# A change to a kernel

A Trainium2 kernel in raw Bass. Each change is traced through the code before it is run; then its result is given, and at the end why.

## The inputs

From the reference program:

~~~python
D_MODEL = 1024
BATCH = 1
SEQ = 128
DEPTH = 2
DEC_BATCH = 1
DEC_SEQ = 512
PAST_LEN = 128
GRID_W = 64
HEAD_DIM = 64
A_HEADS = 6
A_KV = 2
A_GRP = A_HEADS // A_KV
C_HEADS = 6
C_KV = 2
C_GRP = C_HEADS // C_KV
B_GROUPS = 4
B_GROUP_CH = 64
B_WIDTH = B_GROUPS * B_GROUP_CH
A_Q = A_HEADS * HEAD_DIM
A_KVW = A_KV * HEAD_DIM
C_Q = C_HEADS * HEAD_DIM
C_KVW = C_KV * HEAD_DIM
N_BRANCH = 3
WINDOW = 128
BLOCK = 128
CHUNK = 128
N_EXPERTS = 16
EXPERT_FF = 1024
CAP_FACTOR = 2
ROPE_THETA = 10000.0
ROPE_FREQS = HEAD_DIM // 4
EPS = 1e-6
SPLIT_SIZES = (A_Q, A_KVW, A_KVW, B_WIDTH, B_WIDTH, C_Q, C_KVW, C_KVW, N_BRANCH * D_MODEL)
SPLIT_IDX = tuple(int(i) for i in np.cumsum(SPLIT_SIZES)[:-1])
IN_WIDTH = sum(SPLIT_SIZES)
kernel_name = 'hybrid_diffusion_prefix_step'
_drawn_inputs = setup_inputs
def setup_inputs(seed: int = 0) -> dict:
    key = jax.random.key(seed)
    ks = iter(jax.random.split(key, 40))
    def nrm(shape, scale=1.0):
        return jax.random.normal(next(ks), shape, jnp.float32) * scale
    def gain(shape):
        return 1.0 + nrm(shape, 0.02)
    D, E, F = D_MODEL, N_EXPERTS, EXPERT_FF
    return {
        'x_prompt': nrm((BATCH, SEQ, D)),
        'x_sample': nrm((DEC_BATCH, DEC_SEQ, D)),
        'cache_a_k': nrm((DEC_BATCH, DEPTH, PAST_LEN, A_KV, HEAD_DIM)),
        'cache_a_v': nrm((DEC_BATCH, DEPTH, PAST_LEN, A_KV, HEAD_DIM)),
        'cache_c_k': nrm((DEC_BATCH, DEPTH, PAST_LEN, C_KV, HEAD_DIM)),
        'cache_c_v': nrm((DEC_BATCH, DEPTH, PAST_LEN, C_KV, HEAD_DIM)),
        'c': nrm((DEC_BATCH, D)),
        'c_ctx': nrm((D,)),
        'norm1_g': gain((DEPTH, D)),
        'w_mod': nrm((DEPTH, D, 6 * D), 0.5 * D ** -0.5),
        'b_mod': nrm((DEPTH, 6 * D), 0.01),
        'w_in': nrm((DEPTH, D, IN_WIDTH), D ** -0.5),
        'a_q_norm': gain((DEPTH, HEAD_DIM)),
        'a_k_norm': gain((DEPTH, HEAD_DIM)),
        'a_sink': nrm((DEPTH, A_HEADS), 0.5),
        'b_v_norm': gain((DEPTH, B_WIDTH)),
        'b_ws': nrm((DEPTH, B_GROUPS, CHUNK, CHUNK), CHUNK ** -0.5),
        'b_bs': gain((DEPTH, B_GROUPS, CHUNK)),
        'c_q_norm': gain((DEPTH, HEAD_DIM)),
        'c_k_norm': gain((DEPTH, HEAD_DIM)),
        'w_a_o': nrm((DEPTH, A_Q, D), A_Q ** -0.5),
        'w_b_o': nrm((DEPTH, B_WIDTH, D), B_WIDTH ** -0.5),
        'w_c_o': nrm((DEPTH, C_Q, D), C_Q ** -0.5),
        'w_out': nrm((DEPTH, D, D), D ** -0.5),
        'norm2_g': gain((DEPTH, D)),
        'w_router': nrm((DEPTH, D, E), D ** -0.5),
        'b_router': nrm((DEPTH, E), 0.01),
        'w_gate': nrm((DEPTH, E, D, F), D ** -0.5),
        'w_up': nrm((DEPTH, E, D, F), D ** -0.5),
        'w_down': nrm((DEPTH, E, F, D), F ** -0.5),
    }
def setup_inputs(seed=0):
    import zlib
    import numpy as np
    out = dict(_drawn_inputs(seed))
    spreads = {}
    factors = {'cache_a_k': 5.161,
     'cache_a_v': 4.39,
     'cache_c_k': 7.808,
     'cache_c_v': 7.114,
     'norm1_g': 2.931,
     'b_mod': 3.751,
     'a_q_norm': 8.0,
     'a_k_norm': 2.729,
     'a_sink': 8.0,
     'b_v_norm': 8.0,
     'b_bs': 8.0,
     'c_q_norm': 8.0,
     'c_k_norm': 2.906,
     'norm2_g': 6.106,
     'b_router': 8.0}
    for name, (base, spread) in spreads.items():
        noise = np.random.default_rng([zlib.crc32(name.encode()), seed]).standard_normal(out[name].shape)
        drawn = base * np.exp(spread * noise) if base else spread * noise
        out[name] = jnp.asarray(drawn.astype(out[name].dtype))
    for name, factor in factors.items():
        out[name] = (out[name] * factor).astype(out[name].dtype)
    return out
~~~

## The kernel

This version passes the check below. Parts that the changes do not touch are left out, as marked.

~~~python
from contextlib import ExitStack
import concourse.bass as bass
from concourse import mybir
D = 1024
KB = D // 128
NS = 4
NT = NS + 1
DEPTH = 2
HD = 64
QKV = 1792
AQ, AK, AV, BU, BV, CQ, CK, CV = 0, 384, 512, 640, 896, 1152, 1536, 1664
MOD1, MOD2 = 4, 8
# ... lines 13 to 16 left out
E = 16
PAIRS = E // 2
CS, CP = 64, 16
CE = CS + CP
UB = 4
UNITS_E = 2 * 6 * E
# ... lines 23 to 33 left out
PRE = [([(("first", c), (c + 1) % 3) for c in range(3)] if l == 0 else []) + MIXER + (NEXT if l + 1 < DEPTH else [])
# ... lines 35 to 113 left out
def build(nc, A, outs, scratch):
    f32 = mybir.dt.float32
    u32 = mybir.dt.uint32
# ... lines 117 to 121 left out
    x_out = [xs_d] * (DEPTH - 1) + [y_all]
    ctx = ExitStack()
    with ctx:
        def sb(name, shape, dt=f32):
            return ctx.enter_context(nc.sbuf_tensor(name, shape, dt))
        def sem(name):
            return ctx.enter_context(nc.semaphore(name))
# ... lines 129 to 131 left out
        ring = sb("ring", [128, RING, KB, 512])
        with ExitStack() as place:
            HTL = place.enter_context(nc.sbuf_tensor("HTL", [128, NT, KB, 128], f32r))
        X = sb("X", [128, NT * D])
        EP = sb("EP", [128, 4 * 640])
        x = X[:, :].rearrange("p (t d) -> p t d", t=NT)
        prob = EP[:, 0:1280].rearrange("p (b n) -> p b n", b=2)
        probT = EP[:, 1280:2560].rearrange("p (b n) -> p b n", b=2)
        sqa = EP[:, 0:NT * 512].rearrange("p (t n) -> p t n", t=NT)
        sqv = EP[:, 0:NT * 256].rearrange("p (t n) -> p t n", t=NT)
        hm = EP[:, 0:2 * D].rearrange("p (b n) -> p b n", b=2)
        upd = EP[:, 0:256]
        junk2 = EP[:, 1024:2048]
        eo = EP[:, 0:2 * D].rearrange("p (b d) -> p b d", b=2)
        aff = EP[:, 0:NT * E].rearrange("p (t e) -> p t e", t=NT)
        slots = EP[0:48, 128:384].rearrange("p (a n) -> p a n", a=2)
        topv = EP[0:48, 640:704]
        slotT = EP[:, 704:800].rearrange("p (a e) -> p a e", a=2)
        rmax = EP[:, 832:837]
        rsum = EP[:, 840:845]
        rrec = EP[:, 848:853]
        affT = EP[0:48, 1024:1536]
        affT2 = EP[0:48, 1536:2048]
        ident = sb("ident", [128, 128])
        mask = sb("mask", [128, 2, 128])
        rope = sb("rope", [128, 2, NT, HD])
        gain = sb("gain", [128, 2, 2, HD])
        vgain = sb("vgain", [128, 256])
        wsT = sb("wsT", [128, 4, 128])
        cacheV = sb("cacheV", [128, 2, 128])
        condT = sb("condT", [128, KB, 32])
        fold = sb("fold", [128, 32])
        mcol1 = sb("mcol1", [128, DEPTH, 3 * KB])
        modraw = sb("modraw", [128, 4 * KB])
        modcol = sb("modcol", [128, 2, KB, 2])
        bs = sb("bs", [128, 4])
        sink = sb("sink", [128, 6])
        nsink = sb("nsink", [128, 6])
        brt = sb("brt", [128, E])
# ... lines 171 to 176 stand in the diff
        st100 = sb("st100", [128, NT, 20])
        rs100 = sb("rs100", [128, NT, 20])
        mx = sb("mx", [128, 2, 2])
        nm = sb("nm", [128, 2, 2])
        eb = sb("eb", [128, 2, 2])
        sm = sb("sm", [128, 2, 2])
        es = sb("es", [128, 2, 2])
        den = sb("den", [128, 2])
        rden = sb("rden", [128, 2, 2])
        identr = sb("identr", [128, 128], f32r)
        maskr = sb("maskr", [128, 2, 128], f32r)
        with ExitStack() as first:
            def sa(name, shape, dt=f32, scope=first):
                return scope.enter_context(nc.sbuf_tensor(name, shape, dt))
            with ExitStack() as rounded:
                HTH = sa("HTH", [128, NT, KB, 128], f32r, rounded)
            HT = sa("HT", [128, NT, KB, 128])
            WH = sa("WH", [128, 2, KB, 256], f32r)
            Y = sa("Y", [128, NT * QKV])
            SC = sa("SC", [128, 4096])
            QK = sa("QK", [128, 8 * 640 + 2 * 768])
        with ExitStack() as second:
            def sm_(name, shape, dt=f32):
                return second.enter_context(nc.sbuf_tensor(name, shape, dt))
            w_hi = sm_("w_hi", [128, UB, 4, 512], f32r)
            w_lo = sm_("w_lo", [128, UB, 4, 512], f32r)
            xT = sm_("xT", [128, 2, KB, CE], f32r)
            hT = sm_("hT", [128, 2, KB, CE], f32r)
            xg = sm_("xg", [128, 2, D])
            hh = sm_("hh", [128, D])
            sil = sm_("sil", [128, 2, 512])
            g2bc = sm_("g2bc", [128, D])
        gate_s = SC[:, 0:512].rearrange("p (b n) -> p b n", b=2)
        gated = SC[:, 512:768]
        U = SC[:, 1536:4096]
        modpart2 = U[:, 0:512]
        brow = U[0:2, 512:1536].rearrange("p (b n) -> p b n", b=2)
        nrow2 = U[0:2, 1536:2560].rearrange("p (b n) -> p b n", b=2)
        rope_tmp = (EP[:, 1280:1792], U[:, 0:512])
# ... lines 216 to 277 left out
        hq_done = sem("hq_done")
        hq_free = [sem(f"hq_free{b}") for b in range(2)]
        ss_ready = sem("ss_ready")
        ms_ready = sem("ms_ready")
        sd_ready = sem("sd_ready")
        ROOTS = 2 * NT + 2
        xn_ready = sem("xn_ready")
        modcol_ready = sem("modcol_ready")
        ht_hi = sem("ht_hi")
        ht_lo = sem("ht_lo")
        mt_hi = sem("mt_hi")
        wa_hi = sem("wa_hi")
        wa_lo = sem("wa_lo")
        gelu_ready = sem("gelu_ready")
        sq_ready = sem("sq_ready")
        sq_used = sem("sq_used")
        rs_ready = sem("rs_ready")
        gained = sem("gained")
        qk_ready = sem("qk_ready")
        vg_ready = sem("vg_ready")
        v_ready = sem("v_ready")
        s_done = sem("s_done")
        bank_shared = sem("bank_shared")
        nm_ready = sem("nm_ready")
        e_ready = sem("e_ready")
        es_ready = sem("es_ready")
        pt_done = sem("pt_done")
        pt_evac = [sem(f"pt_evac{b}") for b in range(2)]
        p_ready = sem("p_ready")
        raw_ready = sem("raw_ready")
        pv_done = sem("pv_done")
        o_evac = sem("o_evac")
        merged_ready = sem("merged_ready")
        x_ready = sem("x_ready")
        rt_done = sem("rt_done")
        lg_ready = sem("lg_ready")
        pe_ready = sem("pe_ready")
        aff_ready = sem("aff_ready")
        afft_done = sem("afft_done")
# ... lines 317 to 322 stand in the diff
        mq_done = sem("mq_done")
        mq_hi = sem("mq_hi")
        mq_free = [sem(f"mq_free{b}") for b in range(2)]
        hi_ready = sem("hi_ready")
        lo_ready = sem("lo_ready")
        unit_used = sem("unit_used")
        sil_ready = sem("sil_ready")
# ... lines 330 to 336 stand in the diff
        def settle(engine, i):
            engine.sem_inc(waited[i], 1)
        def expert_src(l, c, e, h):
            w = (A["w_gate"], A["w_up"], A["w_gate"], A["w_up"], A["w_down"], A["w_down"])[c]
            n = (0, 0, 1, 1, 0, 1)[c]
            return w[l, e].rearrange("(k p) n -> p k n", p=128)[:, 4 * h:4 * h + 4, 512 * n:512 * n + 512]
        def chunk_src(l, c):
            kind, i = c
            k0, k1 = 0, KB
            if kind == "first":
                w, lo, n = A["w_mod"], 512 * i, 512
            elif kind == "next":
                l, w, lo, n = l + 1, A["w_mod"], 512 * i, 512
            elif kind == "mod":
                w, lo, n = A["w_mod"], 512 * (MOD1 + i), 512
            elif kind == "qkv":
                w, lo = A["w_in"], 512 * i
                n = min(512, QKV - lo)
            elif kind == "gate":
                w, lo, n = A["w_in"], QKV + D * STAGES[i // 2] + 512 * (i % 2), 512
            elif kind == "o":
                br = STAGES[i]
                w, lo, n, k0, k1 = A["w_o"], 0, D, BRANCH[br][0], BRANCH[br][-1] + 1
            else:
                w, lo, n = A["w_out"], 512 * i, 512
            return w[l].rearrange("(k p) n -> p k n", p=128)[:, k0:k1, lo:lo + n]
        def slot_as(l, c, k, n, buf=ring):
            return buf[:, SLOT[l][c]].rearrange("p k n -> p (k n)")[:, 0:k * n].rearrange("p (k n) -> p k n", k=k)
        def unit_cols(l, u, buf):
            c, h = unit_chunk(u)
            return slot_as(l, c, KB, chunk_src(l, c).shape[2], buf)[:, :, 256 * h:256 * h + 256]
        def arrived(engine, l, c):
            engine.wait_ge(ring_ready[SLOT[l][c]], 16 * (LOADED[l][SLOT[l][c]] + TURN[l][c] + 1))
        def qkv_out(copy, p):
            g = 2 * p
            (u, t), b = qkv_group(g), QBANK[p % 3]
            if g + 1 == QG:
                return copy(y[:, t, 256 * u:256 * u + 256], ps[:, b, 0:256])
            v, s = qkv_group(g + 1)
# ... lines 376 to 384 left out
        def raw_of(j, b, first, s):
            if first and b == 0:
# ... lines 387 to 391 left out
        def _(sp):
            sp.dma_start(condrow[0:KB], A["c"][0].rearrange("(k p) -> k p", p=128)).then_inc(cond_in, 16)
            sp.dma_start(condrow[KB:2 * KB], A["c_ctx"].rearrange("(k p) -> k p", p=128)).then_inc(cond_in, 16)
            for l in range(DEPTH):
                def released(c):
                    kind, i = c
                    if kind == "first":
# ... lines 399 to 411 left out
                for c, slot in PRE[l]:
                    if BEFORE[l][c] is not None:
# ... lines 414 to 420 left out
                    if c == ("first", 2):
                        sp.dma_start(HT_chunk, chunk_src(l, ("first", 3))).then_inc(first3_in, 16)
# ... lines 423 to 435 left out
                with sp.Fori(1, E) as e:
                    for c in range(FFC):
                        expert_chunk(6 * e - 2 + c, (c + 1) % RING, e if c < 4 else e - 1, c)
                for c in (4, 5):
                    expert_chunk(6 * E - 6 + c, (c + 6 * E - 6) % RING, E - 1, c)
        @block.gpsimd
        def _(pool):
# ... lines 443 to 453 left out
            for l in range(DEPTH):
# ... lines 455 to 458 left out
                def load_params(l):
                    par(gain.rearrange("p a b d -> p (a b d)"), A["qk_gain"][bass.ds(l, 1)].to_broadcast([128, 4 * HD]))
                    par(vgain[:, :], A["b_v_norm"][bass.ds(l, 1)].to_broadcast([128, 256]))
                    par(sink[:, :], A["a_sink"][bass.ds(l, 1)].to_broadcast([128, 6]))
                    par(brt[:, :], A["b_router"][bass.ds(l, 1)].to_broadcast([128, E]))
# ... lines 464 to 472 left out
                def load_bias(i):
                    pool.dma_start(brow[:, i % 2], A["b_mod"][bass.ds(l, 1), 2 * D + 512 * i:2 * D + 512 * i + 512]
                                   .to_broadcast([2, 512])).then_inc(bias_in[i % 2], 16)
                def store_row(i):
                    pool.wait_ge(mrow_ready, l * MOD2 + i + 1)
                    settle(pool, 2)
                    a = (0, 2, 3, 1)[i // 2]
                    pool.dma_start(g_d[:, a, 512 * (i % 2):512 * (i % 2) + 512], brow[:, i % 2]).then_inc(g_saved, 16)
                    if i + 2 < MOD2:
                        pool.wait_ge(g_saved, 16 * (l * MOD2 + i + 1))
                        settle(pool, 2)
                        load_bias(i + 2)
                def gain_qk(br, t):
# ... lines 486 to 488 left out
                    for i, (lo, n) in enumerate(((0, 6), (384, 2))):
                        yh = y[:, t, base + lo:base + lo + 64 * n].rearrange("p (h d) -> p h d", h=n)
                        pool.tensor_tensor(yh, yh, gain[:, br, i:i + 1].to_broadcast([128, n, HD]), ALU.mult
                                           ).then_inc(gained, 1)
                def save_kv(br):
                    pool.wait_ge(qk_ready, l * 2 * NT + NT * (br + 1))
                    settle(pool, 2)
# ... lines 496 to 500 left out
                for i in range(2):
                    pool.dma_start(nrow2[:, i], A["norm2_g"][bass.ds(l, 1), 512 * i:512 * i + 512].to_broadcast([2, 512])
# ... lines 503 to 518 left out
                for t in range(NT):
# ... lines 520 to 523 left out
                    pool.tensor_tensor(v, v, vgain[:, :], ALU.mult).then_inc(vg_ready, 1)
                    pool.wait_ge(vg_ready, l * NT + t + 1)
                    vh = v.rearrange("p (h d) -> p h d", h=4)
                    pool.tensor_tensor(vh, vh, rs100[:, t, 16:20, None].to_broadcast([128, 4, HD]), ALU.mult
                                       ).then_inc(v_ready, 1)
                save_kv(1)
                pool.wait_ge(g_saved, 16 * MOD2 * (l + 1))
                pool.wait_ge(side_done, l * NSIDE + SIDE["kc", NT - 1] + 1)
                settle(pool, 2)
                for s in range(2):
                    pool.dma_start(g1bc[:, s], g_d[s, 0:1, :].to_broadcast([128, D])).then_inc(g1_ready, 16)
                pool.wait_ge(x_saved, 32)
                for t in range(NT):
                    pool.wait_ge(hq_done, l * HQ + H_M + 2 * t + 2)
                    settle(pool, 2)
                    pool.dma_start(x1[:, t], xs_d[128 * t:128 * t + 128].rearrange("p (a c) -> p a c", a=2)
                                   ).then_inc(x_back[t], 16)
                pool.wait_ge(side_done, (l + 1) * NSIDE)
                settle(pool, 2)
                for a in range(2):
                    for s in range(2):
                        pool.dma_start(modbc[:, a, s], g_d[s, 2 + a:3 + a, :].to_broadcast([128, D])).then_inc(mb_ready, 16)
                for t in range(NT):
                    pool.wait_ge(x_ready, l * WU * NT + wo_group(WU - 1, t) + 1)
                    settle(pool, 2)
                    pool.dma_start(x_out[l][128 * t:128 * t + 128].rearrange("p (a c) -> p a c", a=2), x1[:, t]).then_inc(x1_saved, 16)
                    pool.wait_ge(xn_ready, l * 2 * NT + NT + t + 1)
                    settle(pool, 2)
                    pool.dma_start(xn_d[128 * t:128 * t + 128, :], xn[:, t % 2]).then_inc(xn_saved[t % 2], 16)
                for b, n in ((0, NT - NT // 2), (1, NT // 2)):
                    pool.wait_ge(xn_saved[b], l * (16 * n) + 16 * n)
                pool.wait_ge(rt_done, l + 1)
                settle(pool, 2)
                pool.wait_ge(x1_saved, l * (16 * NT) + 16 * NT)
                for b in range(2):
                    pool.wait_ge(kv_saved[b], 32 * (l + 1))
                pool.sem_inc(moe_init, 2)
                pool.wait_ge(idx_ready, l + 1)
                settle(pool, 2)
                def gather(e):
                    pool.wait_ge(xt_done, l * E + e + 1)
                    settle(pool, 2)
                    pool.indirect_dma_start(xg[0:CE, e % 2], None, xn_d,
                                            bass.IndirectOffsetOnAxis(ap=idx[0:CE, e:e + 1], axis=0)
                                            ).then_inc(xg_ready[e % 2], 16)
# ... lines 569 to 588 stand in the diff
            pe.wait_ge(const_ready, 3)
            pe.wait_ge(cond_silu, 1)
            nc.tensor.transpose(ps[:, 7, 0:16], condrow, ident[0:16, 0:16]).then_inc(cond_done, 1)
            pe.wait_ge(cond_ready, 1)
            def transposes(bank, srcs, done):
                for i, s in enumerate(srcs):
                    last = nc.tensor.transpose(ps[:, bank, 128 * i:128 * i + 128], s, ident[:, :])
                last.then_inc(done, 1)
            for l in range(DEPTH):
                def side(kind, i):
                    pe.wait_ge(side_free, l * NSIDE + SIDE[kind, i] + 1)
                def mod_group(n, chunk):
                    if n:
                        pe.wait_ge(m_free, n)
                    for k in range(KB):
                        q = k % 4
                        last = nc.tensor.matmul(ps[32 * q:32 * q + 32, 4], condT[:, k], chunk[:, k],
                                                start=k < 4, stop=k >= 4, tile_position=(0, 32 * q))
                    last.then_inc(m_done, 1)
                def first_group(at, c):
                    if at == 0 and c == 3:
                        pe.wait_ge(first3_in, 16)
                        mod_group(c, HT_chunk)
                    else:
                        name = ("first" if at == 0 else "next", c)
                        k = max(at - 1, 0)
                        arrived(pe, k, name)
                        mod_group(at * MODS + c, ring[:, SLOT[k][name]])
                def first_cols(at, c):
                    pe.wait_ge(part1_ready, at * MOD1 + c + 1)
                    if at and c == 0:
                        for b in range(2):
                            pe.wait_ge(wo_free[b], at * (WU * NT // 2) + 1)
                    for i in range(4):
                        n = 2 * (4 * c + i)
                        last = nc.tensor.matmul(ps[:, 0, n:n + 2], modpart1[c % 2][:, 128 * i:128 * i + 128], fold[:, 0:2],
                                                start=True, stop=True)
                    last.then_inc(col1_done, 1)
                def fold_rows(i):
# ... lines 628 to 638 left out
                def turn_tile(first, t, srcs):
                    for h in range(2):
                        pe.wait_ge(hq_free[h], l * (HQ // 2) + (first // 2 + t) + 1)
# ... lines 642 to 661 left out
                for g in range(QG):
# ... lines 663 to 671 left out
                    if g == NT:
# ... lines 673 to 675 left out
                        if l:
                            for h in range(2):
                                pe.wait_ge(out_evac[h], l * E)
                            settle(pe, 1)
# ... lines 680 to 820 left out
                def route(t, part=range(KB)):
                    for h in range(2):
                        pe.wait_ge(hq_free[h], l * (HQ // 2) + 2 * NT + t + 2)
                    for k in part:
                        last = nc.tensor.matmul(ps[:, 6, E * t:E * t + E], HT[:, t, k], wr[:, k],
# ... lines 826 to 854 left out
                for t in range(NS):
                    nc.tensor.transpose(ps[0:E, 7, 128 * t:128 * t + 128], aff[:, t], ident[:, :])
# ... lines 857 to 864 left out
                settle(pe, 0)
# ... lines 866 to 868 left out
                def turn_rows(j, b, use, n):
                    pe.wait_ge(xg_ready[b], l * (8 * E) + (j * 16 + 16))
                    for h in range(2):
                        pe.wait_ge(mq_free[h], l * 32 + use + 1)
                        turn_part([xg[0:CE, b, 512 * h + 128 * i:512 * h + 128 * i + 128] for i in range(4)], 4 + h)
                    pe.wait_ge(mq_done, l * 64 + n + 2)
                    pe.sem_inc(xt_done, 1)
                def turn_part(srcs, bank):
                    for i, s in enumerate(srcs):
                        last = nc.tensor.transpose(ps[:, bank, CE * i:CE * i + CE], s, ident[0:CE, 0:CE])
                    last.then_inc(mq_done, 1)
                def chunk(n, u0, lhs, bank):
                    for half in range(2):
                        pe.wait_ge(lo_ready, l * UNITS_E + n + (half + 2))
                        for k in range(4):
                            kb, u = 4 * half + k, u0 + half
                            for i, (a, w) in enumerate(((0, w_hi), (0, w_lo), (1, w_hi))):
                                last = nc.tensor.matmul(ps[0:CE, bank], lhs[:, a, kb], w[:, u, k],
                                                        start=kb == 0 and i == 0, stop=kb == KB - 1 and i == 2)
                        last.then_inc(unit_used, 1)
                def step(j, b, first, last_pair):
                    e = 2 * j + b
                    start = b == 0 and first
# ... lines 892 to 912 left out
                def turn_hidden(e, freed):
                    for h in range(2):
                        pe.wait_ge(hh_ready, l * 32 + (2 * e + h + 1))
                        pe.wait_ge(mq_free[h], l * 32 + (2 * e + freed))
                        turn_part([hh[0:CE, 512 * h + 128 * i:512 * h + 128 * i + 128] for i in range(4)], 4 + h)
                def down(e, n, h):
                    if h == 0:
                        for b in range(2):
                            pe.wait_ge(mq_free[b], l * 32 + (2 * e + 2))
                    pe.wait_ge(out_evac[h], l * E + (e - 1))
                    chunk(n + 2 * h, 2 * h, hT, 6 + h)
                pe.wait_ge(moe_init, l * 2 + 2)
                if ahead:
                    pe.wait_ge(col1_ready, l + 2)
                turn_rows(0, 0, 0, 0)
                step(0, 0, True, False)
                step(0, 1, True, False)
                with pe.Fori(1, PAIRS - 1) as j:
                    step(j, 0, False, False)
                    step(j, 1, False, False)
                step(PAIRS - 1, 0, False, True)
                step(PAIRS - 1, 1, False, True)
                for h in range(2):
                    pe.wait_ge(mq_free[h], l * 32 + 33)
                for h in range(2):
                    pe.wait_ge(out_evac[h], l * E + E - 1)
                    chunk(UNITS_E - 4 + 2 * h, 2 * h, xT, 6 + h)
        @block.scalar
        def _(act):
            act.wait_ge(cond_in, 32)
            nc.scalar.activation(condrow, condrow, ACT.Silu).then_inc(cond_silu, 1)
            act.wait_ge(cond_ready, 1)
            arrived(act, 0, ("first", 1))
            for t in range(NS):
                act.dma_start(x[:, t], A["x_sample"][0, 128 * t:128 * t + 128]).then_inc(x_in[t], 16)
            act.dma_start(x[:, NS], A["x_prompt"][0]).then_inc(x_in[NS], 16)
            act.dma_start(rope[:, :, :, :], A["rope"]).then_inc(rope_in, 16)
            for l in range(DEPTH):
                def square(i, t):
                    act.wait_ge(ss_ready, l * 2 * NT + (i * NT + t + 1))
                    nc.scalar.activation((junk1, halves(junk2))[i], (x, x1)[i][:, t], ACT.Square, accum_out=st5[:, t:t + 1]).then_inc(ss_ready, 1)
                def root(i, out, src):
# ... lines 955 to 961 stand in the diff
                    for t in range(NT):
                        act.wait_ge(x_in[t], l * 16 + 16)
                        square(0, t)
                    for t in range(NT):
                        root(t, rs5[:, t:t + 1], st5[:, t:t + 1])
                def split(u):
                    arrived(act, l, unit_chunk(u)[0])
                    v, w = u - U_GATE, u - U_WO
                    if w >= 2:
                        act.wait_ge(wo_done, l * (WU * NT) + NT * (w - 1))
                    elif v >= 2:
                        act.wait_ge(gt_done, l * GROUPS_G + NT * (v - 1))
                    elif u >= 2:
                        act.wait_ge(g_done, l * QG + NT * (u - 1))
                    nc.scalar.activation(WH[:, u % 2], unit_cols(l, u, ring), ACT.Copy).then_inc(wa_hi, 1)
                def first_part(at, c):
                    act.wait_ge(m_done, at * MODS + c + 1)
                    if at * MOD1 + c > 1:
                        act.wait_ge(col1_done, at * MOD1 + c - 1)
                    nc.scalar.activation(modpart1[c % 2], ps[:, 4], ACT.Copy).then_inc(m_free, 1)
                    act.wait_ge(m_free, at * MODS + c + 1)
                    act.sem_inc(part1_ready, 1)
                def first_cols(at):
                    act.wait_ge(col1_done, (at + 1) * MOD1)
                    if at:
                        act.wait_ge(modcol_ready, at)
                    nc.scalar.activation(modraw[:, :], ps[:, 0, 0:4 * KB], ACT.Copy).then_inc(col1_ready, 1)
                if l == 0:
                    for c in range(MOD1):
                        if c == MOD1 - 1:
                            norms()
                        first_part(0, c)
                    first_cols(0)
                else:
                    split(0)
                    split(1)
                    norms()
                act.wait_ge(modcol_ready, l + 1)
                for t in range(NT):
# ... lines 1001 to 1149 left out
                def hi(n, u, raw):
                    act.wait_ge(half_ready[raw[0]][u % 2], 16 * l * (E * FFC // RING) + 16 * (raw[1] + 1))
# ... lines 1152 to 1156 left out
                def parts(dst, n):
                    for h in range(2):
                        act.wait_ge(mq_done, l * 64 + (n + h + 1))
                        nc.scalar.activation(dst[:, 0, 4 * h:4 * h + 4], ps[:, 4 + h, 0:4 * CE].rearrange("p (k n) -> p k n", k=4),
                                             ACT.Copy).then_inc(mq_hi, 1)
                def step(j, b, first, last_pair):
                    e = 2 * j + b
                    start = b == 0 and first
                    n = 0 if start else 12 * e - 4
                    for s in range(8 if start else 12):
                        hi(n + s + AHEAD, s + AHEAD, raw_of(j, b, first, s + AHEAD))
                        if s == 1 and not start:
                            parts(hT, 4 * e)
                        if s in (2, 6):
                            used(n + s - 1)
                            nc.scalar.activation(sil[0:CE, s // 4], ps[0:CE, s // 4], ACT.Silu).then_inc(sil_ready, 1)
# ... lines 1173 to 1193 left out
        def _(dve):
# ... lines 1195 to 1202 left out
            nc.vector.tensor_reduce(fold[:, :], ident.rearrange("p (j s) -> p s j", j=4), axis=AX.X, op=ALU.add
# ... lines 1204 to 1207 left out
            TT, TS, STT = nc.vector.tensor_tensor, nc.vector.tensor_scalar, nc.vector.scalar_tensor_tensor
            for l in range(DEPTH):
# ... lines 1210 to 1218 left out
                def link_top(ins):
                    link(ins)
                    settle(dve, 3)
                def h_out(t):
# ... lines 1223 to 1226 left out
                    for k in range(4):
                        last = TS(hm[:, t % 2, 512 + 128 * k:640 + 128 * k], ps[:, 3, 128 * k:128 * k + 128],
                                  modcol[:, 1, 4 + k, s:s + 1], modcol[:, 0, 4 + k, s:s + 1], ALU.mult, ALU.add)
# ... lines 1230 to 1238 left out
                def mean(i, t):
                    dve.wait_ge(ss_ready, l * 2 * NT + (i * NT + t + 2))
                    TS(st5[:, t:t + 1], st5[:, t:t + 1], 1.0 / D, EPS, ALU.mult, ALU.add).then_inc(ms_ready, 1)
                def normalise(t):
# ... lines 1243 to 1246 left out
                    TS(xn[:, t % 2], x[:, t], rs5[:, t:t + 1], None, ALU.mult).then_inc(xn_ready, 1)
# ... lines 1248 to 1257 left out
                for a in range(2):
                    link(TT(modcol[:, a], modraw[:, 16 * a:16 * a + 16].rearrange("p (k s) -> p k s", s=2),
                            wide(mcol1[:, l, KB * a:KB * a + KB]), ALU.add))
                STT(modcol[:, 1], modcol[:, 1], 1.0, wide(mcol1[:, l, 2 * KB:3 * KB]), ALU.add, ALU.mult
# ... lines 1262 to 1279 left out
                def mod_row(i):
# ... lines 1281 to 1283 left out
                    if i // 2 != 2:
                        TT(row, row, ps[0:2, 5], ALU.add).then_inc(mrow_ready, 1)
                    else:
                        link(TT(row, row, ps[0:2, 5], ALU.add))
                        dve.wait_ge(nrow_in, 32 * (l + 1))
                        STT(row, row, 1.0, nrow2[:, i % 2], ALU.add, ALU.mult).then_inc(mrow_ready, 1)
                def rotate(br, t):
# ... lines 1291 to 1295 left out
                    link(TT(yh, yh, rs100[:, t, 8 * br:8 * br + 8, None].to_broadcast([128, 8, HD]), ALU.mult))
# ... lines 1297 to 1299 left out
                    for b in range(2):
                        link(TT(t4[:, :, :, b], y4[:, :, :, 1 - b],
                                s4[:, None, :, b].to_broadcast([128, 8, 2, 16]), ALU.mult))
                    link(TT(yh, yh, rope[:, 0, t:t + 1].to_broadcast([128, 8, HD]), ALU.mult))
# ... lines 1304 to 1306 left out
                    TT(pair3(qpair, "p (g v d) -> p v g d"), pair3(yb[:, 0:384], "p (v g d) -> p v g d"),
                       pair3(tmp[:, 0:384], "p (v g d) -> p v g d"), ALU.add)
                    TT(yb[:, 384:512], yb[:, 384:512], tmp[:, 384:512], ALU.add).then_inc(qk_ready, 1)
                    dve.wait_ge(qk_ready, l * 2 * NT + NT * br + t + 1)
                def sums(i, src, n, lo):
                    dve.wait_ge(sq_ready, l * 3 + i + 1)
                    nc.vector.tensor_reduce(st100[:, :, lo:lo + n], heads(src, n), axis=AX.X, op=ALU.add
                                            ).then_inc(sq_used, 1)
                    dve.wait_ge(sq_used, l * 3 + i + 1)
                def mean_heads(lo, hi):
                    TS(st100[:, :, lo:hi], st100[:, :, lo:hi], 1.0 / HD, EPS, ALU.mult, ALU.add).then_inc(ms_ready, 1)
                for p in range(QP):
# ... lines 1319 to 1325 left out
                    if p == 4:
                        dve.wait_ge(par_ready, l * 16 * PARS + 16 * PARS)
                        link(TS(nsink[:, :], sink[:, :], -1.0, None, ALU.mult))
# ... lines 1329 to 1345 left out
                def peak(j):
# ... lines 1347 to 1350 left out
                    link(nc.vector.tensor_reduce(mx[:, b], s_pair[:, :, 0:n], axis=AX.X, op=ALU.max))
                    if br == 0:
                        link(STT(nm[:, b], mx[:, b], -SCALE, of(nsink), ALU.mult, ALU.min))
                        TT(eb[:, b], nm[:, b], of(sink), ALU.add).then_inc(nm_ready, 1)
                    else:
                        TS(nm[:, b], mx[:, b], -SCALE, None, ALU.mult).then_inc(nm_ready, 1)
# ... lines 1357 to 1362 left out
                def weights(j):
# ... lines 1364 to 1366 left out
                    if br == 0:
                        dve.wait_ge(es_ready, l * (NP // 2) + j + 1)
                        link(TT(den[:, :], sm[:, b], es[:, b], ALU.add))
# ... lines 1370 to 1372 left out
                    for kv in range(2):
                        TS(prob[:, kv, 0:n], prob[:, kv, 0:n], rden[:, b, kv:kv + 1], None, ALU.mult).then_inc(p_ready, 1)
# ... lines 1375 to 1378 left out
                def mlp(t):
                    dve.wait_ge(side_done, l * NSIDE + SIDE["mlp", t] + 1)
                    for g in range(4):
                        u = y[:, t, BU + 64 * g:BU + 64 * g + 64]
                        last = STT(u, ps[:, 7, 64 * g:64 * g + 64], bs[:, g:g + 1], u, ALU.add, ALU.mult)
                    last.then_inc(side_free, 1)
                def project(o):
# ... lines 1386 to 1390 left out
                    if s == 0:
                        STT(m, m, 1.0, ps[:, 7, 0:256], ALU.add, ALU.mult).then_inc(side_free, 1)
                    else:
                        STT(gated, gate_s[:, o % 2], 1.0, ps[:, 7, 0:256], ALU.add, ALU.mult).then_inc(side_free, 1)
                        dve.wait_ge(side_free, l * NSIDE + SIDE["proj", o] + 2)
                        TT(m, m, gated, ALU.add).then_inc(merged_ready, 1)
# ... lines 1397 to 1423 left out
                def merged_lo(t):
                    for h in range(2):
                        dve.wait_ge(mt_hi, l * 2 * NT + 2 * t + h + 1)
                        STT(HTL[:, t, 4 * h:4 * h + 4], ps[:, 2 + h].rearrange("p (s n) -> p s n", s=4), 0.5,
                            HTH[:, t, 4 * h:4 * h + 4].bitcast(f32), ALU.mult, ALU.subtract).then_inc(hq_free[h], 1)
# ... lines 1429 to 1434 left out
                def h2(t):
# ... lines 1436 to 1443 left out
                    link(STT(halves(xn[:, t % 2]), x1[:, t], rs5[:, t:t + 1], halves(modbc[:, 1, s]), ALU.mult, ALU.mult))
                    TT(xn[:, t % 2], xn[:, t % 2], modbc[:, 0, s], ALU.add).then_inc(xn_ready, 1)
# ... lines 1446 to 1449 left out
                for w, t in [(w, t) for w in range(2) for t in range(NT)] + [(w, t) for t in range(NT) for w in (2, 3)]:
# ... lines 1451 to 1459 left out
                        TT(upd, ps[:, g % 2, 0:256], g1bc[:, s, c], ALU.mult).then_inc(wo_free[g % 2], 1)
                        dve.wait_ge(wo_free[g % 2], l * (WU * NT // 2) + g // 2 + 2)
                        TT(xq, xq, upd, ALU.add).then_inc(x_ready, 1)
                        dve.wait_ge(x_ready, l * WU * NT + g + 1)
                        if w == WU - 1:
                            if t:
                                h2_out(t - 1)
                            mean(1, t)
                            h2(t)
                h2_out(NT - 1)
                dve.wait_ge(rt_done, l + 1)
                bc = lambda a: a[:, :, None].to_broadcast([128, NT, E])
                link(TT(aff, ps[:, 6, 0:NT * E].rearrange("p (t e) -> p t e", t=NT), brt[:, None, :].to_broadcast([128, NT, E]), ALU.add))
                link(nc.vector.tensor_reduce(rmax, aff, axis=AX.X, op=ALU.max))
                TT(aff, aff, bc(rmax), ALU.subtract).then_inc(lg_ready, 1)
                dve.wait_ge(pe_ready, l + 1)
                link(nc.vector.tensor_reduce(rsum, aff, axis=AX.X, op=ALU.add))
                link(nc.vector.reciprocal(rrec, rsum))
                TT(aff, aff, bc(rrec), ALU.mult).then_inc(aff_ready, 1)
                link_top(nc.vector.memset(affT, -1.0e30))
                dve.wait_ge(afft_done, l + 1)
                nc.vector.tensor_copy(affT[0:E, :], ps[0:E, 7])
                link(nc.vector.tensor_copy(affT[32:48, 0:128], ps[32:48, 6, 0:128]))
                w, rest = affT, affT2
                for r in range(0, CS, 8):
                    link_top(nc.vector.max(out=topv[:, r:r + 8], in_=w))
                    if r + 8 < CS:
                        mark(nc.vector.match_replace(out=rest, in_to_replace=topv[:, r:r + 8], in_values=w, imm_value=-1.0e30))
                    mark(nc.vector.max_index(out=topi[:, r:r + 8], in_max=topv[:, r:r + 8], in_values=w))
                    w, rest = rest, w
                    if r + 8 < CS:
                        done(1)
                        settle(dve, 0)
                done(0)
                for h in range(2):
                    nc.vector.tensor_copy(slots[:, 0, 64 * h:64 * h + 64], topi[:, :])
                    link_top(nc.vector.tensor_copy(slots[:, 1, 64 * h:64 * h + 64], topv))
                dve.sem_inc(slots_ready, 1)
                dve.wait_ge(slott_done, l + 1)
                link(nc.vector.tensor_copy(slotT.rearrange("p a e -> p (a e)"), ps[:, 7, 0:96]))
                nc.vector.tensor_copy(colv[0:CS, :], slotT[0:CS, 1, 0:E])
# ... lines 1501 to 1506 stand in the diff
                    dve.wait_ge(hi_ready, l * UNITS_E + (n + 1))
                    TT(w_lo[:, u % UB], ring[:, raw[0], 4 * (u % 2):4 * (u % 2) + 4], w_hi[:, u % UB].bitcast(f32),
                       ALU.subtract).then_inc(lo_ready, 1)
                def parts(dst, n):
                    for h in range(2):
                        dve.wait_ge(mq_hi, l * 64 + (n + h + 1))
                        TT(dst[:, 1, 4 * h:4 * h + 4], ps[:, 4 + h, 0:4 * CE].rearrange("p (k n) -> p k n", k=4),
# ... lines 1514 to 1521 stand in the diff
                def step(j, b, first, last_pair):
                    e = 2 * j + b
                    start = b == 0 and first
                    n = 0 if start else 12 * e - 4
                    for s in range(8 if start else 12):
                        if s in (4, 8) or (s == 7 and start):
                            h = 0 if s == 4 else 1
                            dve.wait_ge(sil_ready, l * 32 + (2 * e + h + 1))
# ... lines 1530 to 1536 stand in the diff
                        if s == (7 if start else 9) and not (b and last_pair):
                            parts(xT, 4 * e + 2)
                        if s == 10 and b and last_pair:
                            parts(xT, 4 * e + 2)
                            weighted(e - 1, 1 - b, 0, n + 9)
                    if not start and not (b and last_pair):
                        weighted(e - 1, 1 - b, 0, n + 9, first is not False)
                for u in range(2):
                    lo(u, u, raw_of(0, 0, True, u))
                parts(xT, 0)
                lo(2, 2, raw_of(0, 0, True, 2))
                step(0, 0, True, False)
                dve.wait_ge(g2_ready, l * 32 + 32)
                step(0, 1, True, False)
                step(1, 0, None, False)
                step(1, 1, False, False)
                with dve.Fori(2, PAIRS - 1) as j:
                    step(j, 0, False, False)
                    step(j, 1, False, False)
                step(PAIRS - 1, 0, False, True)
                step(PAIRS - 1, 1, False, True)
                weighted(E - 2, 0, 1, UNITS_E - 5)
                lo(UNITS_E - 1, 3, raw_of(PAIRS - 1, 1, False, 15))
                weighted(E - 1, 1, 0, UNITS_E - 3)
                weighted(E - 1, 1, 1, UNITS_E - 1)
def kernel(**inputs):
    import numpy as np
    import concourse.bacc as bacc
    from concourse.bass_utils import run_bass_kernel_spmd as run
    a = {k: np.asarray(v) for k, v in inputs.items()}
    by_pair = lambda w: w.reshape(DEPTH, 2, 3, HD, D).transpose(0, 2, 1, 3, 4).reshape(DEPTH, 6 * HD, D)
    a["w_o"] = np.concatenate([by_pair(a.pop("w_a_o")), by_pair(a.pop("w_c_o")), a.pop("w_b_o")], axis=1)
    a["qk_gain"] = np.concatenate([a.pop("a_q_norm"), a.pop("a_k_norm"), a.pop("c_q_norm"), a.pop("c_k_norm")], axis=1)
    flat = lambda v: v[0].reshape(DEPTH, 128, 128)
    a["cache_k"] = np.stack([flat(a.pop("cache_a_k")), flat(a.pop("cache_c_k"))], axis=2)
    a["cache_v"] = np.stack([flat(a.pop("cache_a_v")), flat(a.pop("cache_c_v"))], axis=2)
    a["b_bs"] = a["b_bs"].transpose(0, 2, 1)
    n = np.arange(512)
    freq = np.float32(10000.0) ** (-np.arange(16, dtype=np.float32) / np.float32(16))
# ... lines 1576 to 1584 left out
    a["mod1_cols"] = np.concatenate([cols(a["b_mod"][:, 0:2 * D]), cols(a.pop("norm1_g"))], axis=2)
# ... lines 1586 to 1599 left out
~~~

## The check

Each version is built for the chip and then run in the instruction-level simulator with its race detector on. The run must end, and the outputs must be finite and agree with the reference within bounds. A version can fail by a data race, a semaphore race, a deadlock, NaN or inf, wrong values, a read of memory that it has not written, or a refusal by the build. The simulator fills memory that was never written with NaN and refuses most reads of bytes that still belong to an earlier tile.

## Change 1, to the kernel above

~~~diff
--- before.py
+++ after.py
@@ -171,6 +171,7 @@
         wr = sb("wr", [128, KB, E])
         topi = sb("topi", [48, CS], u32)
         idx = sb("idx", [128, E], u32)
+        idx2 = sb("idx2", [128, 2, E], u32)
         colv = sb("colv", [128, E])
         st5 = sb("st5", [128, NT])
         rs5 = sb("rs5", [128, NT])
@@ -317,6 +318,7 @@
         slots_ready = sem("slots_ready")
         slott_done = sem("slott_done")
         idx_ready = sem("idx_ready")
+        idx2_ready = sem("idx2_ready")
         moe_init = sem("moe_init")
         xg_ready = [sem(f"xg_ready{b}") for b in range(2)]
         xt_done = sem("xt_done")
@@ -330,7 +332,7 @@
         hh_ready = sem("hh_ready")
         out_evac = [sem(f"out_evac{b}") for b in range(2)]
         mb_ready = sem("mb_ready")
-        eo_saved = sem("eo_saved")
+        eo_saved = [sem(f"eo_saved{h}") for h in range(2)]
         dve_step = sem("dve_step")
         pool_step = sem("pool_step")
         waited = [sem(f"waited_{e}") for e in ("dve", "pe", "pool", "act")]
@@ -569,20 +571,25 @@
                 def scatter(e):
                     for h in range(2):
                         pool.wait_ge(out_evac[h], l * E + e + 1)
-                    if l or e:
-                        pool.wait_ge(eo_saved, 16 * (l * E + e))
-                    settle(pool, 2)
-                    pool.indirect_dma_start(x_out[l], bass.IndirectOffsetOnAxis(ap=idx[0:CE, e:e + 1], axis=0),
-                                            eo[0:CE, e % 2], None, compute_op=ALU.add).then_inc(eo_saved, 16)
+                        if l or e:
+                            pool.wait_ge(eo_saved[h], 16 * (l * E + e))
+                        settle(pool, 2)
+                        pool.indirect_dma_start(x_out[l].rearrange("r (h c) -> (r h) c", h=2),
+                                                bass.IndirectOffsetOnAxis(ap=idx2[0:CE, h, e:e + 1], axis=0),
+                                                eo[0:CE, e % 2, 512 * h:512 * h + 512], None, compute_op=ALU.add
+                                                ).then_inc(eo_saved[h], 16)
                 for e in range(3):
                     gather(e)
+                pool.wait_ge(idx2_ready, 2 * (l + 1))
+                settle(pool, 2)
                 if l + 1 < DEPTH:
                     load_params(l + 1)
                 for e in range(E):
                     if e + 3 < E:
                         gather(e + 3)
                     scatter(e)
-                pool.wait_ge(eo_saved, 16 * E * (l + 1))
+                for h in range(2):
+                    pool.wait_ge(eo_saved[h], 16 * E * (l + 1))
         @block.tensor
         def _(pe):
             pe.sem_inc(unit_used, UB)
@@ -955,7 +962,8 @@
                     act.wait_ge(ms_ready, l * ROOTS + i + 1)
                     nc.scalar.activation(out, src, ACT.Sqrt).then_inc(sd_ready, 1)
                 if l:
-                    act.wait_ge(eo_saved, 16 * E * l)
+                    for h in range(2):
+                        act.wait_ge(eo_saved[h], 16 * E * l)
                     for t in range(NT):
                         act.dma_start(x[:, t], xs_d[128 * t:128 * t + 128]).then_inc(x_in[t], 16)
                 def norms():
@@ -1501,6 +1509,9 @@
                 nc.vector.tensor_copy(colv[CS:CE, :], slotT[CS:CE, 1, 32:48])
                 nc.vector.tensor_copy(idx[0:CS, :], slotT[0:CS, 0, 0:E])
                 TS(idx[CS:CE, :], slotT[CS:CE, 0, 32:48], 512.0, None, ALU.add).then_inc(idx_ready, 1)
+                for h in range(2):
+                    TS(idx2[0:CS, h], slotT[0:CS, 0, 0:E], 2.0, float(h), ALU.mult, ALU.add)
+                    TS(idx2[CS:CE, h], slotT[CS:CE, 0, 32:48], 2.0, 1024.0 + h, ALU.mult, ALU.add).then_inc(idx2_ready, 1)
                 dve.wait_ge(moe_init, l * 2 + 2)
                 dve.wait_ge(idx_ready, l + 1)
                 def lo(n, u, raw):
@@ -1514,8 +1525,8 @@
                            dst[:, 0, 4 * h:4 * h + 4].bitcast(f32), ALU.subtract).then_inc(mq_free[h], 1)
                 def weighted(e, b, h, n, first=False):
                     dve.wait_ge(unit_used, l * UNITS_E + (n + 1 + UB))
-                    if h == 0 and not first:
-                        dve.wait_ge(eo_saved, l * (16 * E) + (16 * e - 16))
+                    if not first:
+                        dve.wait_ge(eo_saved[h], l * (16 * E) + (16 * e - 16))
                     c = slice(512 * h, 512 * h + 512)
                     STT(eo[0:CE, b, c], ps[0:CE, 6 + h], colv[0:CE, bass.ds(e, 1)], g2bc[0:CE, c],
                         ALU.mult, ALU.mult).then_inc(out_evac[h], 1)
@@ -1530,7 +1541,7 @@
                             dve.wait_ge(unit_used, l * UNITS_E + (n + 4 * h + 4 + UB))
                             TT(hh[0:CE, 512 * h:512 * h + 512], sil[0:CE, h], ps[0:CE, 2 + h], ALU.mult).then_inc(hh_ready, 1)
                         if s == 1 and not (first and b < 2):
-                            weighted(e - 2, b, 1, n - 1)
+                            weighted(e - 2, b, 1, n - 1, type(e) is int and e < 4)
                         lo(n + s + AHEAD, s + AHEAD, raw_of(j, b, first, s + AHEAD))
                         if s == 2 and not start:
                             parts(hT, 4 * e)
~~~

### Trace

1. Hunks in order.
 - `idx2` is a new SBUF tensor, [128, 2, E] u32, 128 bytes per partition.
 - `idx2_ready` is a new semaphore.
 - `eo_saved` becomes a list of two.
 - `scatter(e)` becomes two accumulating indirect DMAs of 512 columns each, into `x_out[l]` viewed as `(r h) c`, with a per-half wait and increment. Pool waits for `idx2_ready` before the scatters, and for both `eo_saved[h]` at the end.
 - The scalar queue waits for both `eo_saved[h]` before reloading x.
 - Vector fills `idx2` from `slotT` with four TS instructions per layer.
 - `weighted` waits on `eo_saved[h]` for both halves, and its s == 1 call passes a `first` flag.

2. Do the new row numbers address the right bytes? The view turns row r, columns 512h to 512h+511, into row 2r+h of width 512. For sample rows the code computes `slotT*2.0 + float(h)`. For prompt rows it computes `slotT*2.0 + 1024.0 + h`, which equals 2*(512+slot)+h. With slot 127 and h = 1 this gives 1279, the last of 1280 rows. All values are far below 2^24, so fp32 arithmetic is exact. The source `eo[0:CE, e % 2, 512*h:...]` is [80, 512], matching the 512-wide rows, and the offset column `idx2[0:CE, h, e:e+1]` is one word per partition. Values close.

3. Is every byte of `idx2` used written first? For each h, TS writes partitions 0 to 63, then TS writes 64 to 79 and increments `idx2_ready`. Per layer that is 2, and Pool waits for `2 * (l + 1)`: 2, then 4. The unincremented TS precedes the incrementing one on Vector's queue, and the Trainium skill's PSUM page calls that queue strict FIFO. The last increment covers all four writes. Partitions 80 and above are never read. Operands are one SBUF input and one SBUF output starting at the same partition (0 or 64), with two immediates: legal for Vector.

4. `slotT` is `EP[:, 704:800]`, and `eo` is `EP[:, 0:2048]`, so eo buffer 0, half 1 (columns 512 to 1023) lies over it. Vector's `dve.wait_ge(idx_ready, l + 1)` follows an increment that precedes the idx2 instructions, so it does not cover their reads. Can `weighted(0, 0, 1)` overwrite `slotT` while they read? Between them Vector issues the `lo` instructions, each incrementing `lo_ready`. TensorE's `chunk` waits on `lo_ready` and increments `unit_used`, and `weighted` waits on `unit_used` for `n + 1 + UB`. A `lo` behind the four TS on the strict FIFO must complete first. Partitions 0 to 79 are therefore free long before the write, so this suspicion closes.

5. Is `idx2` rewritten in layer 1 while a layer 0 scatter still reads its offsets? Pool ends layer 0 with waits for `eo_saved[h]` at 16*16 = 256 for both h. ACT waits for the same 256 on both before reloading x, and Vector's routing depends on that x through `x_in`. No old offset reader remains. That wait also covers both halves of `xs_d` before the reload.

6. Buffer reuse of `eo`. Scatter of expert e in half h leaves `eo_saved[h]` at 16*(l*E+e+1). Writing buffer e % 2 needs expert e-2 saved: 16*(l*E+e-1), precisely `l*(16*E) + (16*e - 16)`. Half 1 used to be covered by the half-0 wait on a whole-row DMA; now each half waits on its own count.
 - step(0, 1, True) calls weighted(0, 0, 0) with first True.
 - step(1, 0, None), e = 2: weighted(0, 0, 1) has e < 4, so no wait; weighted(1, 1, 0) has `None is not False`, True.
 - step(1, 1, False), e = 3: weighted(1, 1, 1) skips; weighted(2, 0, 0) waits for 16, scatter 0 half 0.
 - Fori, j = 2: e is a loop value, not int, so the flag is False; weighted(2, 0, 1) waits for `eo_saved[1]` >= 16, scatter 0 half 1.
 - j = 7 is a Python int, e = 14 or 15, not below 4: waits.
 - The tail weighted(14, 0, 1) waits for 208, and weighted(15, 1, 0) and (15, 1, 1) wait for 224.
 Only experts 0 and 1 skip, when nothing of this layer occupies the buffers; step 5 closes the layer boundary.

7. Can the new waits form a cycle? weighted(2, 0, 1) in step e = 4 needs scatter(0) half 1, which needs `out_evac[1]` at 1, given in step e = 2, and the earlier `gather(3)`. The gather's `xt_done` increments come from TensorE turns; their initial credit is in left-out lines and is unchanged. Scatter(e) half 0 needs scatter(e-1) half 0, and likewise for half 1. The half-0 issue no longer waits for `out_evac[1]`, so it is only earlier. The half-1 wait asks for an older scatter than the half-0 wait in the previous step (`weighted(2, 0, 0)` at e = 3 already needs scatter 0). No cycle appears.

8. Semaphore meeting: each `eo_saved[h]` has at most one DMA in flight, because `eo_saved[h] >= 16*(l*E+e)` precedes the next issue. The DMA page's shared-semaphore hazard does not apply. With l = e = 0 there is nothing to wait for.

9. DRAM: can half 0 and half 1 be in flight together, and do they collide? Yes, they can, since nothing waits between them. The DMA page warns that an accumulate loses writes to the same bytes. Half 0 touches only even rows of the view and half 1 only odd rows, so no byte is shared whatever indices come out. Within one half, experts that select the same token are ordered by the per-half wait. Half 1 of e-1 may overlap half 0 of e, again odd against even. Within one DMA, sample and prompt rows are distinct ranges. A detector that charged each scatter with the whole tensor would object, but no printed line shows that, and the bytes are disjoint.

10. In SBUF, half 0 of `eo` can be read while Vector writes half 1: columns 0-511 against 512-1023 of one buffer, disjoint. The growth is 128 bytes and two semaphores; the total cannot be formed with `RING` left out. `rearrange` on `x_out[l]` merges adjacent dims of a row-major tensor, and tensor handles elsewhere (`gain.rearrange`) accept it. How `y_all` is declared is left out.

11. Weighing: indices, counts, flags and reuse all close. The riskiest new access is the pair of unordered accumulating scatters, closed by `idx2` having parity h. The overlap of `slotT` with `eo` comes next, closed by `lo_ready` and `unit_used`. The forecast is a pass, with residual doubt over how coarsely the detector sees indirect destinations.

Verdict before the run: it passes the check (chance of passing: 77 in 100).

### Result

The version passed the check. It also gave the right result on a Trainium2 chip.

## Why change 1 passed

A near version was refused by the build:

~~~text
AssertionError: indirect_dma_start: the indexed AP [[1024, 640], [1, 512]] (in_ when in_offset is given, out when out_offset is given) must be contiguous. The chip reads each indexed row at base + index * (product of the sizes after the offset axis) and ignores the AP's strides. Index a contiguous view instead, for example flatten the tensor and multiply the indices by the real row stride.
  line 1600, in kernel: build(nc, aps, outs, scratch)
  line 441, in build: @block.gpsimd
  line 586, in _: scatter(e)
  line 575, in scatter: pool.indirect_dma_start(x_out[l][:, 512 * h:512 * h + 512],
~~~

From that version to this one (the hunks that bear on the fault; one other is left out):

~~~diff
--- before.py
+++ after.py
@@ -172,4 +172,5 @@
         topi = sb("topi", [48, CS], u32)
         idx = sb("idx", [128, E], u32)
+        idx2 = sb("idx2", [128, 2, E], u32)
         colv = sb("colv", [128, E])
         st5 = sb("st5", [128, NT])
@@ -318,4 +319,5 @@
         slott_done = sem("slott_done")
         idx_ready = sem("idx_ready")
+        idx2_ready = sem("idx2_ready")
         moe_init = sem("moe_init")
         xg_ready = [sem(f"xg_ready{b}") for b in range(2)]
@@ -573,10 +575,12 @@
                             pool.wait_ge(eo_saved[h], 16 * (l * E + e))
                         settle(pool, 2)
-                        pool.indirect_dma_start(x_out[l][:, 512 * h:512 * h + 512],
-                                                bass.IndirectOffsetOnAxis(ap=idx[0:CE, e:e + 1], axis=0),
+                        pool.indirect_dma_start(x_out[l].rearrange("r (h c) -> (r h) c", h=2),
+                                                bass.IndirectOffsetOnAxis(ap=idx2[0:CE, h, e:e + 1], axis=0),
                                                 eo[0:CE, e % 2, 512 * h:512 * h + 512], None, compute_op=ALU.add
                                                 ).then_inc(eo_saved[h], 16)
                 for e in range(3):
                     gather(e)
+                pool.wait_ge(idx2_ready, 2 * (l + 1))
+                settle(pool, 2)
                 if l + 1 < DEPTH:
                     load_params(l + 1)
@@ -1506,4 +1510,7 @@
                 nc.vector.tensor_copy(idx[0:CS, :], slotT[0:CS, 0, 0:E])
                 TS(idx[CS:CE, :], slotT[CS:CE, 0, 32:48], 512.0, None, ALU.add).then_inc(idx_ready, 1)
+                for h in range(2):
+                    TS(idx2[0:CS, h], slotT[0:CS, 0, 0:E], 2.0, float(h), ALU.mult, ALU.add)
+                    TS(idx2[CS:CE, h], slotT[CS:CE, 0, 32:48], 2.0, 1024.0 + h, ALU.mult, ALU.add).then_inc(idx2_ready, 1)
                 dve.wait_ge(moe_init, l * 2 + 2)
                 dve.wait_ge(idx_ready, l + 1)
~~~

The place most likely to break is the addressing of the half-row scatter.

The near version indexed `x_out[l][:, 512 * h:512 * h + 512]`, whose pattern `[[1024, 640], [1, 512]]` has a row step of 1024 but rows of 512. The build refused it. The deciding rule is in the message: the chip addresses each indexed row at base plus index times the product of the sizes after the offset axis, and ignores the strides. Row r would therefore have been placed 512·r elements on from the base, not 1024·r. That consequence was not run, since the build stopped.

This version uses `x_out[l].rearrange("r (h c) -> (r h) c", h=2)`, a contiguous [1280, 512] view, and `idx2` carries the matching row number 2r+h. Sample rows get `2.0` and `float(h)`; prompt rows get `1024.0 + h`, which is 2·512+h. Row 639 with h = 1 gives 1279, the last row.

The offsets are written before use: Pool waits for `idx2_ready` at `2 * (l + 1)`, and Vector raises it twice per layer, each time after both partition ranges. The parity of `idx2` also keeps the unordered accumulates of the two halves on different bytes, which the DMA page's accumulate warning requires.

The trace in hindsight. The forecast was right. Step 2 decided it: row r, half h is row 2r+h of width 512, and the arithmetic recounts to 1279. The trace never tested whether the indexed view is contiguous, the rule that refused the near version.

Step 7 is false in "The half-1 wait asks for an older scatter than the half-0 wait in the previous step": both ask for scatter 0, at 16·2−16 = 16. The no-cycle conclusion still stands.

Steps 7 and 10 leaned on left-out lines, for the `xt_done` credit, `RING` and the declaration of `y_all`. The result settles the doubts about detector coarseness, space and the view.

To carry over. When an indirect DMA is split into column pieces, check that the indexed view is contiguous and that the indices are rescaled to the row width of that view, offsets for each piece and each row range included.
